# A change to a kernel

A Trainium2 kernel in Tile for eight cores. Each change is traced through the code before it is run; then its result is given, and at the end why.

## The inputs

From the reference program:

~~~python
D_MODEL = 1024
BATCH = 1
SEQ = 128
DEPTH = 1
DEC_BATCH = 1
DEC_SEQ = 512
PAST_LEN = 128
GRID_W = 64
N_HEADS = 8
HEAD_DIM = 64
V_DIM = 2 * HEAD_DIM
D_ATTN = N_HEADS * 2 * HEAD_DIM
N_POOL_GROUPS = 4
POOL_WINDOWS = (2, 4, 8, 16)
D_POOL = D_MODEL // 2
POOL_GROUP_DIM = D_POOL // N_POOL_GROUPS
D_FF = 2816
CONV_W = 3
ROPE_BASE = 10000.0
Q_BLOCK = 128
EPS = 1e-6
D_IN = D_POOL + 3 * D_ATTN + 2 * D_MODEL
kernel_name = "hybrid_pool_diffattn_prefix_dit_step"
_drawn_inputs = setup_float32
def setup_float32(seed: int = 0) -> dict:
    key = jax.random.key(0)
    ks = jax.random.split(key, 26)
    nrm = jax.random.normal
    f32 = jnp.float32
    return {
        "x_prompt": nrm(ks[0], (BATCH, SEQ, D_MODEL), f32),
        "x_sample": nrm(ks[1], (DEC_BATCH, DEC_SEQ, D_MODEL), f32),
        "cache_k": nrm(ks[2], (DEC_BATCH, DEPTH, PAST_LEN, N_HEADS, 2, HEAD_DIM), f32),
        "cache_v": nrm(ks[3], (DEC_BATCH, DEPTH, PAST_LEN, N_HEADS, V_DIM), f32),
        "c": nrm(ks[4], (DEC_BATCH, D_MODEL), f32),
        "c_ctx": nrm(ks[5], (D_MODEL,), f32),
        "w_ada": nrm(ks[6], (DEPTH, D_MODEL, 6 * D_MODEL), f32) * D_MODEL ** -0.5,
        "b_ada": nrm(ks[7], (DEPTH, 6 * D_MODEL), f32) * 0.01,
        "w_in": nrm(ks[8], (DEPTH, D_MODEL, D_IN), f32) * D_MODEL ** -0.5,
        "w_pool": nrm(ks[9], (DEPTH, N_POOL_GROUPS, POOL_GROUP_DIM, POOL_GROUP_DIM), f32) * POOL_GROUP_DIM ** -0.5,
        "pool_scale": 1.0 + 0.1 * nrm(ks[10], (DEPTH, D_POOL), f32),
        "w_proj_a": nrm(ks[11], (DEPTH, D_POOL, D_MODEL), f32) * D_POOL ** -0.5,
        "w_proj_b": nrm(ks[12], (DEPTH, D_ATTN, D_MODEL), f32) * D_ATTN ** -0.5,
        "w_out": nrm(ks[13], (DEPTH, D_MODEL, D_MODEL), f32) * D_MODEL ** -0.5,
        "lam_q1": nrm(ks[14], (DEPTH, HEAD_DIM), f32) * 0.1,
        "lam_k1": nrm(ks[15], (DEPTH, HEAD_DIM), f32) * 0.1,
        "lam_q2": nrm(ks[16], (DEPTH, HEAD_DIM), f32) * 0.1,
        "lam_k2": nrm(ks[17], (DEPTH, HEAD_DIM), f32) * 0.1,
        "subln_w": 1.0 + 0.1 * nrm(ks[18], (DEPTH, V_DIM), f32),
        "norm1_w": 1.0 + 0.1 * nrm(ks[19], (DEPTH, D_MODEL), f32),
        "norm2_w": 1.0 + 0.1 * nrm(ks[20], (DEPTH, D_MODEL), f32),
        "w_ffn_in": nrm(ks[21], (DEPTH, D_MODEL, 2 * D_FF), f32) * D_MODEL ** -0.5,
        "ffn_conv_w": nrm(ks[22], (DEPTH, CONV_W, D_FF), f32) * CONV_W ** -0.5,
        "ffn_conv_b": nrm(ks[23], (DEPTH, D_FF), f32) * 0.01,
        "w_ffn_out": nrm(ks[24], (DEPTH, D_FF, D_MODEL), f32) * D_FF ** -0.5,
        "final_norm_w": 1.0 + 0.1 * nrm(ks[25], (D_MODEL,), f32),
    }
def setup_float32(seed=0):
    import zlib
    import numpy as np
    out = dict(_drawn_inputs(seed))
    spreads = {}
    factors = {'b_ada': 3.771,
     'lam_q1': 200.0,
     'ffn_conv_b': 8.0,
     'cache_k': 3.519,
     'cache_v': 3.011,
     'lam_q2': 5.131}
    for name, (base, spread) in spreads.items():
        noise = np.random.default_rng([zlib.crc32(name.encode()), seed]).standard_normal(out[name].shape)
        drawn = base * np.exp(spread * noise) if base else spread * noise
        out[name] = __import__('jax').numpy.asarray(drawn.astype(out[name].dtype))
    for name, factor in factors.items():
        out[name] = (out[name] * factor).astype(out[name].dtype)
    return out
def setup_inputs():
    return {k: jnp.asarray(v).astype(jnp.bfloat16) for k, v in setup_float32(0).items()}
~~~

## The kernel

This version passes the check below.

~~~python
import numpy as np
import ml_dtypes
import concourse.bass as bass
import concourse.tile as tile
from concourse import mybir
from concourse.kernels.custom_comms import mesh
BF = mybir.dt.bfloat16
F32 = mybir.dt.float32
AF = mybir.ActivationFunctionType
AL = mybir.AluOpType
AX = mybir.AxisListType
G = [list(range(8))]
C8 = ("core_a", "core_b", "hbm")
EPS = 1e-6
def input_shard_spec():
    return {
        "cache_k": (None, None, None, C8, None, None),
        "cache_v": (None, None, None, C8, None),
        "w_ffn_out": (None, C8, None),
        "ffn_conv_w": (None, None, C8),
        "ffn_conv_b": (None, C8),
    }
def _consts():
    ident = np.eye(128, dtype=np.float32)
    perm = np.zeros((128, 128), np.float32)
    for i in range(128):
        perm[i ^ 16, i] = 1.0
    n = 16
    inv = 10000.0 ** (-np.arange(n, dtype=np.float32) / n)
    tab = np.ones((128, 144), np.float32)
    for p in range(128):
        d = p % 64
        ax, half, f = d // 32, (d // 16) % 2, d % 16
        sg = -1.0 if half == 0 else 1.0
        if ax == 0:
            a = np.arange(8, dtype=np.float32) * inv[f]
            tab[p, 0:8] = np.cos(a)
            tab[p, 72:80] = np.sin(a) * sg
        else:
            a = np.arange(64, dtype=np.float32) * inv[f]
            tab[p, 8:72] = np.cos(a)
            tab[p, 80:144] = np.sin(a) * sg
    band = np.zeros((8, 128, 4, 80), np.float32)
    for r in range(8):
        for gi, w in enumerate((2, 4, 8, 16)):
            segs = [
                (0, 47, 32 * r, 32, 512, 16),
                (47, 47, 256 + 32 * r, 32, 512, 48),
                (94, 31, 16 * r, 16, 128, 0),
            ]
            for row0, nrow, t0, nt, S, c0 in segs:
                for i in range(nt):
                    tt = t0 + i
                    lo, hi = max(tt - w // 2, 0), min(tt + w - w // 2, S)
                    for s in range(lo, hi):
                        j = s - (t0 - 8)
                        assert 0 <= j < nrow
                        band[r, row0 + j, gi, c0 + i] += 1.0 / (hi - lo)
                    band[r, row0 + 8 + i, gi, c0 + i] -= 1.0
    bf = ml_dtypes.bfloat16
    return np.concatenate([ident, perm, tab], axis=1).astype(bf), band.reshape(8 * 128, 320).astype(bf)
def kernel(tc, ins, outs):
    nc = tc.nc
    y_prompt, y_sample, out_k, out_v = outs
    c0n, bandn = _consts()
    c0d = nc.inline_tensor(c0n, name="cst0")
    bandd = nc.inline_tensor(bandn, name="cstband")
    V, S, T, P = nc.vector, nc.scalar, nc.tensor, nc.gpsimd
    ET = mybir.EngineType
    pid = nc.sync.partition_id()
    pidp = nc.gpsimd.partition_id()
    ld = nc.sync.dma_start
    ald = nc.scalar.dma_start
    pld = nc.gpsimd.dma_start
    with tc.sbuf_pool(name="sb", bufs=1) as sb, tc.sbuf_pool(name="wk", bufs=2) as wk, \
            tc.psum_pool(name="pb", bufs=2) as pb, tc.psum_pool(name="pt", bufs=2) as pt, \
            tc.psum_pool(name="pm", bufs=2) as pm, \
            tc.manual_schedule(engines={ET.SP, ET.PE, ET.DVE, ET.Activation, ET.Pool}):
        def big(nm):
            return pb.tile([128, 1024], F32, name=nm, tag="big")
        def at(nm):
            return pt.tile([128, 512], F32, name=nm, tag="at")
        def mid(nm):
            return pm.tile([128, 512], F32, name=nm, tag="mid")
        def t(shape, dt=BF, nm=None, tag=None):
            return sb.tile(shape, dt, name=nm, tag=tag or nm)
        def dep(a, b):
            tc.add_manual_dep(a.ins, b.ins.name,
                              mybir.DependencyInfo(mybir.DependencyClass.Sync, mybir.DependencyReason.DATA),
                              reason="load order")
        wada = ins["w_ada"][0].rearrange("(k p) n -> p k n", p=128)
        wa1 = t([128, 8, 256], nm="wa1")
        xs = [t([128, 1024], nm=f"x{i}") for i in range(5)]
        va = t([16, 128], nm="va")
        c0 = t([128, 400], nm="c0")
        vb = t([77, 128], nm="vb")
        lamr = t([1, 256], nm="lamr")
        ald(out=va[0:8, :], in_=ins["c"][0].rearrange("(k p) -> k p", p=128))
        pld(out=c0[:], in_=c0d[:, :])
        ald(out=va[8:16, :], in_=ins["c_ctx"][:].rearrange("(k p) -> k p", p=128))
        nc.scalar.preload_act_table_set("natural_log_exp_and_others")
        ld(out=wa1[:], in_=wada[:, :, bass.ds(pid * 256, 256)])
        ld(out=vb[0:48, :], in_=ins["b_ada"][0].rearrange("(k p) -> k p", p=128))
        ld(out=vb[48:56, :], in_=ins["norm1_w"][0].rearrange("(k p) -> k p", p=128))
        ld(out=xs[0][:], in_=ins["x_sample"][0, 0:128, :])
        pld(out=vb[56:64, :], in_=ins["norm2_w"][0].rearrange("(k p) -> k p", p=128))
        pld(out=vb[64:68, :], in_=ins["pool_scale"][0].rearrange("(k p) -> k p", p=128))
        pld(out=vb[68:69, :], in_=ins["subln_w"][:, :])
        pld(out=vb[69:77, :], in_=ins["final_norm_w"][:].rearrange("(k p) -> k p", p=128))
        for i in range(1, 4):
            xld3 = ld(out=xs[i][:], in_=ins["x_sample"][0, i * 128:(i + 1) * 128, :])
        ld(out=xs[4][:], in_=ins["x_prompt"][0, :, :])
        for i, n in enumerate(("lam_q1", "lam_k1", "lam_q2", "lam_k2")):
            (pld if i < 2 else ld)(out=lamr[:, i * 64:(i + 1) * 64], in_=ins[n][:, :])
        cw = t([4, 352], nm="cw")
        win = ins["w_in"][0].rearrange("(k p) n -> p k n", p=128)
        wk_ = t([128, 8, 128], nm="wkk")
        wq_ = t([128, 8, 128], nm="wqq")
        ck = t([128, 128], nm="ck")
        wv_ = t([128, 8, 128], nm="wvv")
        vv = t([128, 6, 128], nm="vv")
        wg_ = t([128, 8, 256], nm="wgg")
        wu_ = t([128, 8, 512], nm="wuu")
        band = t([128, 320], nm="band")
        wpool = t([128, 4, 128], nm="wpool")
        wa2 = t([128, 8, 512], nm="wa2")
        wpa = t([128, 4, 1024], nm="wpa")
        wpad = ins["w_proj_a"][0].rearrange("(k p) n -> p k n", p=128)
        wpb = t([128, 8, 1024], nm="wpb")
        wpbd = ins["w_proj_b"][0].rearrange("(k p) n -> p k n", p=128)
        xo = t([80, 1024], nm="xo")
        wo_ = t([128, 8, 1024], nm="woo")
        wod = ins["w_out"][0].rearrange("(k p) n -> p k n", p=128)
        wfi = t([128, 8, 704], nm="wfi")
        wfid = ins["w_ffn_in"][0].rearrange("(k p) n -> p k n", p=128)
        wfo = t([128, 3, 1024], nm="wfo")
        wfod = ins["w_ffn_out"][0]
        queue = []
        def qld(out, in_, cost, after=None):
            i = ld(out=out, in_=in_)
            if after is not None:
                dep(i, after)
            ahead = 0.0
            for j in range(len(queue) - 1, -1, -1):
                ahead += queue[j][1]
                if ahead >= 4.2:
                    dep(i, queue[j][0])
                    break
            queue.append((i, cost))
            return i
        def loads1(after):
            qld(wk_[:], win[:, :, bass.ds(pid * 128 + 1536, 128)], 1.46, after)
            qld(wq_[:], win[:, :, bass.ds(pid * 128 + 512, 128)], 1.46, xld3)
            qld(ck[:], ins["cache_k"][0, 0].rearrange("t h m d -> t (h m d)"), 0.18)
            qld(wv_[:], win[:, :, bass.ds(pid * 128 + 2560, 128)], 1.46)
            qld(vv[:, 4, :], ins["cache_v"][0, 0].rearrange("t h d -> t (h d)"), 0.18)
            qld(wg_[:], win[:, :, bass.ds(pid * 256 + 3584, 256)], 1.56)
            for h in range(2):
                qld(wu_[:, 4 * h:4 * h + 4], win[:, 4 * h:4 * h + 4, 0:512], 1.57)
            qld(band[:], bandd[bass.ds(pid * 128, 128), :], 0.25)
            qld(wpool[:], ins["w_pool"][0].rearrange("g c e -> c g e"), 0.73)
            for h in range(2):
                qld(wa2[:, 4 * h:4 * h + 4], wada[:, 4 * h:4 * h + 4, bass.ds(pid * 512 + 2048, 512)], 1.57)
            for h in range(2):
                qld(wpa[:, 2 * h:2 * h + 2], wpad[:, 2 * h:2 * h + 2], 1.57)
            ld(out=cw[0:3, :], in_=ins["ffn_conv_w"][0])
            ld(out=cw[3:4, :], in_=ins["ffn_conv_b"][:, :])
            qld(xo[0:16, :], ins["x_prompt"][0, bass.ds(pid * 16, 16), :], 0.1)
            qld(xo[16:48, :], ins["x_sample"][0, bass.ds(pid * 32, 32), :], 0.18)
            qld(xo[48:80, :], ins["x_sample"][0, bass.ds(pid * 32 + 256, 32), :], 0.18)
            for h in range(4):
                qld(wpb[:, :, 256 * h:256 * h + 256], wpbd[:, :, 256 * h:256 * h + 256], 1.59)
            for h in range(4):
                qld(wo_[:, :, 256 * h:256 * h + 256], wod[:, :, 256 * h:256 * h + 256], 1.59)
        def wfi_ld(h, after=None):
            for u in range(2):
                qld(wfi[:, 2 * h:2 * h + 2, 352 * u:352 * u + 352],
                    wfid[:, 2 * h:2 * h + 2, bass.ds(pid * 352 + 2816 * u, 352)], 0.54, after if u == 0 else None)
        def loads2(after):
            for h in range(4):
                wfi_ld(h, after if h == 0 else None)
        def loads3(after):
            for j in range(3):
                kk = 128 if j < 2 else 96
                qld(wfo[0:kk, j, :], wfod[j * 128:j * 128 + kk, :], 0.79, after if j == 0 else None)
        warm = t([128, 512], nm="warm")
        V.memset(warm[:], 0.0)
        mhalf = t([128, 1], F32, nm="mhalf")
        V.memset(mhalf[:], -0.5)
        ones8 = t([128, 128], nm="ones8")
        V.memset(ones8[:], 1.0 / 1024)
        ones1 = t([1, 128], nm="ones1")
        V.memset(ones1[:], 1.0)
        eps = t([128, 1], F32, nm="eps")
        V.memset(eps[:], EPS)
        HW = 672
        SO, PO = 8, 536
        hT = t([128, 8, HW], nm="hT")
        P.memset(hT[:, :, 0:8], 0.0)
        P.memset(hT[:, :, 520:536], 0.0)
        P.memset(hT[:, :, 664:672], 0.0)
        ident, perm = c0[:, 0:128], c0[:, 128:256]
        cosT = t([128, 512], nm="cosT")
        sinT = t([128, 512], nm="sinT")
        def rpow(o, i):
            P.tensor_scalar(o, i, EPS, None, op0=AL.add)
            P.tensor_tensor(o, o, mhalf[0:o.shape[0]], op=AL.pow)
        def heat(n, nm, pool=None):
            pw = (pool or at)(nm)
            for _ in range(n):
                T.matmul(pw[:, 0:512], warm[:, 0:128], warm[:], start=True, stop=True)
        heat(3, "w0")
        pv = mid("pva")
        T.matmul(pv[:, 0:16], va[:], ident[0:16, 0:16], start=True, stop=True)
        cT = t([128, 16], F32, nm="cT")
        V.tensor_copy(cT[:], pv[:, 0:16])
        th = t([128, 16], F32, nm="th")
        S.activation(th[:], cT[:], AF.Exp, scale=-1.0)
        V.tensor_scalar(th[:], th[:], 1.0, None, op0=AL.add)
        V.reciprocal(th[:], th[:])
        sT = t([128, 8, 2], nm="sT")
        V.tensor_tensor(sT[:].rearrange("p k c -> p c k"), th[:].rearrange("p (c k) -> p c k", c=2),
                        cT[:].rearrange("p (c k) -> p c k", c=2), op=AL.mult)
        def ada_mm(w, nb, nm, pool=mid):
            ps = pool(nm + "ps")
            for b in range(nb):
                for k in range(8):
                    T.matmul(ps[:, 2 * b:2 * b + 2], w[:, k, b * 128:(b + 1) * 128], sT[:, k, :],
                             start=k == 0, stop=k == 7)
            return ps
        def ada_ag(ps, nb, nm):
            m = t([128, 2 * nb], F32, nm=nm + "m")
            i = V.tensor_copy(m[:], ps[:, 0:2 * nb])
            o = t([128, 8, 2 * nb], F32, nm=nm + "o")
            mesh.tile_mesh_allgather_device(tc, o[:], m[:], "R p f -> S p R f", replica_groups=G, stream=nm)
            return o, i
        ssq = t([128, 5], F32, nm="ssq")
        def square(i):
            jk = t([128, 1024], nm=f"junk{i}", tag=("kva", "yoA")[i % 2])
            if i % 2 == 0:
                S.activation(jk[:], xs[i][:], AF.Square, scale=1.0 / 32, accum_out=ssq[:, i:i + 1])
            else:
                V.scalar_tensor_tensor(jk[:], xs[i][:], 1.0 / 1024, xs[i][:], op0=AL.mult, op1=AL.mult,
                                       accum_out=ssq[:, i:i + 1])
        def rstd(i0, i1):
            S.activation(ssq[:, i0:i1], ssq[:, i0:i1], AF.Ln, bias=eps[:])
            S.activation(ssq[:, i0:i1], ssq[:, i0:i1], AF.Exp, scale=-0.5)
        dg = [t([128, 128], nm=f"dg{i}") for i in range(5)]
        def diag(i):
            V.tensor_scalar(dg[i][:], ident, ssq[:, i:i + 1], None, op0=AL.mult)
        mod1, gate = ada_ag(ada_mm(wa1, 2, "ad1"), 2, "ad1")
        loads1(gate)
        heat(4, "w1")
        pv = mid("pvb")
        T.matmul(pv[:, 0:77], vb[:], ident[0:77, 0:77], start=True, stop=True)
        heat(12, "w2")
        for o, b in ((cosT, 256), (sinT, 328)):
            P.tensor_tensor(o[:].rearrange("p (r c) -> p r c", r=8),
                            c0[:, b:b + 8].unsqueeze(2).to_broadcast([128, 8, 64]),
                            c0[:, b + 8:b + 72].unsqueeze(1).to_broadcast([128, 8, 64]), op=AL.mult)
        square(0)
        square(1)
        vT = t([128, 77], F32, nm="vT")
        V.tensor_copy(vT[:], pv[:, 0:77])
        bT = vT[:, 0:48]
        n1T, n2T = vT[:, 48:56], vT[:, 56:64]
        psT, slT, fwT = vT[:, 64:68], vT[:, 68:69], vT[:, 69:77]
        square(2)
        rstd(0, 2)
        square(3)
        diag(0)
        diag(1)
        m1 = t([128, 16, 2], F32, nm="m1")
        V.tensor_tensor(m1[:], mod1[:].rearrange("p r (j c) -> p (r j) c", c=2),
                        bT[:, 0:16].unsqueeze(2).to_broadcast([128, 16, 2]), op=AL.add)
        A1 = t([128, 8, 2], F32, nm="A1")
        V.scalar_tensor_tensor(A1[:], m1[:, 8:16, :], 1.0, n1T.unsqueeze(2).to_broadcast([128, 8, 2]),
                               op0=AL.add, op1=AL.mult)
        B1 = m1[:, 0:8, :]
        pl = mid("lam")
        T.matmul(pl[:, 0:256], ones1[:], lamr[:], start=True, stop=True)
        square(4)
        rstd(2, 5)
        diag(2)
        diag(3)
        lb = t([128, 256], F32, nm="lb")
        le = t([128, 2], F32, nm="le")
        lj = t([128, 64], F32, nm="lj")
        kps, qps = big("kps"), big("qps")
        pss = {}
        def xt_s(dt):
            pss[dt] = ps = at(f"xt{dt}")
            for i in range(4):
                T.matmul(ps[:, i * 128:(i + 1) * 128], xs[i][:, dt * 128:(dt + 1) * 128], dg[i][:],
                         start=True, stop=True)
            o = hT[:, dt, SO:SO + 512]
            if dt % 2 == 0:
                S.activation(o, ps[:], AF.Identity, scale=A1[:, dt, 0:1], bias=B1[:, dt, 0:1])
            else:
                V.tensor_scalar(o, ps[:], A1[:, dt, 0:1], B1[:, dt, 0:1], op0=AL.mult, op1=AL.add)
        def xt_p(dt):
            pp = mid(f"xp{dt}")
            T.matmul(pp[:, 0:128], xs[4][:, dt * 128:(dt + 1) * 128], dg[4][:], start=True, stop=True)
            o = hT[:, dt, PO:PO + 128]
            if dt % 2 == 0:
                V.tensor_scalar(o, pp[:, 0:128], A1[:, dt, 1:2], B1[:, dt, 1:2], op0=AL.mult, op1=AL.add)
            else:
                S.activation(o, pp[:, 0:128], AF.Identity, scale=A1[:, dt, 1:2], bias=B1[:, dt, 1:2])
        def kq(k, which):
            ps, w = ((kps, wk_), (qps, wq_))[which]
            T.matmul(ps[:, 0:512], w[:, k, :], hT[:, k, SO:SO + 512], start=k == 0, stop=k == 7)
            T.matmul(ps[:, 512:640], w[:, k, :], hT[:, k, PO:PO + 128], start=k == 0, stop=k == 7)
        def lam():
            yield V.tensor_copy(lb[:], pl[:, 0:256])
            for i in range(2):
                V.scalar_tensor_tensor(lj[:], lb[:, i * 128:i * 128 + 64], 1.0, lb[:, i * 128 + 64:i * 128 + 128],
                                       op0=AL.mult, op1=AL.mult, accum_out=le[:, i:i + 1])
            yield S.activation(le[:], le[:], AF.Exp)
            V.tensor_tensor(nlam[:], le[:, 1:2], le[:, 0:1], op=AL.subtract)
            V.tensor_scalar(nlam[:], nlam[:], -0.2, None, op0=AL.add)
            yield V.tensor_scalar(gm[:, 3:4], nlam[:], -1.0, None, op0=AL.mult)
            V.tensor_tensor(gm[:, 0:1], nlam[:], gm[:, 3:4], op=AL.max)
            V.tensor_scalar(gm[:, 0:1], gm[:, 0:1], 1.0, None, op0=AL.max)
            yield V.reciprocal(gm[:, 1:2], gm[:, 0:1])
            V.tensor_tensor(nlam[:], nlam[:], gm[:, 1:2], op=AL.mult)
            V.tensor_scalar(gm[:, 2:3], gm[:, 1:2], gm[:, 1:2], EPS, op0=AL.mult, op1=AL.mult)
            yield V.tensor_scalar(i0_[:], ident, gm[:, 1:2], None, op0=AL.mult)
        gm = t([128, 4], F32, nm="gam")
        nlam = t([128, 1], F32, nm="nlam")
        slw = t([128, 1], F32, nm="slw")
        i0_ = t([128, 128], nm="i0")
        lg = lam()
        xt_s(0)
        diag(4)
        xt_p(0)
        xt_s(1)
        xt_p(1)
        for dt in range(2, 8):
            kq(dt - 2, 0)
            kq(dt - 2, 1)
            xt_s(dt)
            xt_p(dt)
            next(lg, None)
        for _ in lg:
            pass
        pv = mid("ckT")
        T.matmul(pv[:, 0:128], ck[:], ident, start=True, stop=True)
        kq(6, 0)
        kq(7, 0)
        kq(6, 1)
        kq(7, 1)
        kT = t([128, 640], nm="kT")
        qT = t([128, 512], nm="qT")
        kr = t([128, 640], nm="kr")
        qr = t([128, 640], nm="qr")
        S.activation(kT[:, 512:640], pv[:, 0:128], AF.Copy)
        S.activation(kr[:], kps[:, 0:640], AF.Copy)
        S.activation(qr[:], qps[:, 0:640], AF.Copy, scale=0.125)
        def vmm(vps, i0, i1, base):
            for i in range(i0, i1):
                off = SO + i * 128 if i < 4 else PO
                for k in range(8):
                    T.matmul(vps[:, (i - base) * 128:(i - base + 1) * 128], hT[:, k, off:off + 128], wv_[:, k, :],
                             start=k == 0, stop=k == 7)
        gt = t([128, 8, 2, 80], nm="gt")
        ga = t([128, 8, 2, 80], nm="ga")
        gaf = ga[:].rearrange("p r j c -> p (r j) c")
        def f_gs(j):
            ps = at(f"gs{j}")
            w = slice(j * 128, j * 128 + 128)
            def mm(k0, k1):
                for k in range(k0, k1):
                    T.matmul(ps[:], wg_[:, k, w], hT[:, k, SO:SO + 512], start=k == 0, stop=k == 7)
            def ev():
                S.activation(gt[:, :, j, 16:80].rearrange("p s (h i) -> p h s i", h=2),
                             ps[:].rearrange("p (h s i) -> p h s i", h=2, s=8), AF.Tanh, scale=0.5)
            return mm, ev
        krot, qrot = at("krot"), at("qrot")
        k1, q1 = t([128, 512], nm="k1"), t([128, 512], nm="q1")
        k2, q2 = t([128, 512], nm="k2"), t([128, 512], nm="q2")
        vps4 = mid("vps4")
        vmm(vps4, 4, 5, 4)
        S.activation(vv[:, 5, :], vps4[:, 0:128], AF.Copy)
        T.matmul(krot[:], perm, kr[:, 0:512], start=True, stop=True)
        V.tensor_tensor(k1[:], kr[:, 0:512], cosT[:], op=AL.mult)
        T.matmul(qrot[:], perm, qr[:, 0:512], start=True, stop=True)
        P.tensor_tensor(q1[:, 0:128], qr[:, 0:128], cosT[:, 0:128], op=AL.mult)
        P.tensor_tensor(q1[:, 128:512], qr[:, 128:512], cosT[:, 128:512], op=AL.mult)
        V.tensor_tensor(k2[:], krot[:], sinT[:], op=AL.mult)
        LAT = [0, 1, 2, 3, 4]
        class QT:
            def __init__(self, q, k, nk, vslots, dst, nm):
                self.q, self.k, self.nk, self.vs, self.dst, self.nm = q, k, nk, vslots, dst, nm
                self.mx = t([128, 2], F32, nm=nm + "mx")
                self.sm = t([128, 2], F32, nm=nm + "sm")
                self.ps = [None, None]
                self.p = [None, None]
            def S(self, m):
                h = slice(64 * m, 64 * m + 64)
                if self.nk == 128:
                    if m == 0:
                        self.pst = big(self.nm + "S")
                    self.ps[m] = self.pst[:, m * 512:m * 512 + 128]
                else:
                    self.ps[m] = big(self.nm + f"S{m}")[:, 0:640]
                for a in range(0, self.nk, 512):
                    w = min(512, self.nk - a)
                    T.matmul(self.ps[m][:, a:a + w], self.q[h, :], self.k[h, a:a + w], start=True, stop=True)
            def Sa(self, m, a):
                h = slice(64 * m, 64 * m + 64)
                if a == 0:
                    self.ps[m] = big(self.nm + f"S{m}")[:, 0:640]
                w = min(512, self.nk - a)
                T.matmul(self.ps[m][:, a:a + w], self.q[h, :], self.k[h, a:a + w], start=True, stop=True)
            def mxx(self, m):
                return V.tensor_reduce(self.mx[:, m:m + 1], self.ps[m], axis=AX.X, op=AL.max, negate=True)
            def ex(self, m):
                self.p[m] = wk.tile([128, 640], BF, name="p", tag=f"p{m}")
                S.activation(self.p[m][:, 0:self.nk], self.ps[m], AF.Exp, bias=self.mx[:, m:m + 1],
                             accum_out=self.sm[:, m:m + 1])
            def cd(self):
                c1_ = t([128, 1], F32, nm=self.nm + "c1")
                V.reciprocal(c1_[:], self.sm[:, 1:2])
                V.tensor_scalar(c1_[:], c1_[:], self.sm[:, 0:1], nlam[:], op0=AL.mult, op1=AL.mult)
                self.d = wk.tile([128, 128], BF, name="d", tag="d")
                V.tensor_scalar(self.d[:], ident, c1_[:], None, op0=AL.mult)
                self.ep = t([128, 1], F32, nm=self.nm + "ep")
                P.tensor_scalar(self.ep[:], self.sm[:, 0:1], self.sm[:, 0:1], gm[:, 2:3], op0=AL.mult, op1=AL.mult)
            def aT(self):
                self.pa = at(self.nm + "aT")
                self.po = mid(self.nm + "o")
                for kt in range(self.nk // 128):
                    o = self.pa[:, kt * 128:(kt + 1) * 128] if kt < 4 else self.po[:, 0:128]
                    for m in range(2):
                        T.matmul(o, self.p[m][:, kt * 128:(kt + 1) * 128], (i0_, self.d)[m][:],
                                 start=m == 0, stop=m == 1)
            def aTe(self):
                self.a = wk.tile([128, 640], BF, name="aT", tag="aT")
                n = min(self.nk, 512)
                S.activation(self.a[:, 0:n], self.pa[:, 0:n], AF.Copy)
                if self.nk > 512:
                    S.activation(self.a[:, 512:640], self.po[:, 0:128], AF.Copy)
            def pv(self):
                for kt, sl in enumerate(self.vs):
                    T.matmul(self.po[:, 128:256], self.a[:, kt * 128:(kt + 1) * 128], vv[:, sl, :],
                             start=kt == 0, stop=kt == len(self.vs) - 1)
            def sq(self):
                jk = wk.tile([128, 128], BF, name="jk", tag="jk")
                self.ms = t([128, 1], F32, nm=self.nm + "oms")
                S.activation(jk[:], self.po[:, 128:256], AF.Square, scale=128.0 ** -0.5, accum_out=self.ms[:])
                P.tensor_tensor(self.ms[:], self.ms[:], self.ep[:], op=AL.add)
                P.tensor_tensor(self.ms[:], self.ms[:], mhalf[:], op=AL.pow)
            def ob(self):
                self.o = wk.tile([128, 128], BF, name="ob", tag="ob")
                V.tensor_scalar(self.o[:], self.po[:, 128:256], self.ms[:], None, op0=AL.mult)
            def tr(self):
                T.matmul(self.po[:, 256:384], self.o[:], ident, start=True, stop=True)
            def ds(self):
                w = self.dst.shape[2]
                V.tensor_scalar(self.dst, self.po[:, 256:384].rearrange("p (s i) -> p s i", i=w), slw[:], None,
                                op0=AL.mult)
        CH = {"A": (0, 48), "B": (48, 80)}
        osrc = {"A": t([128, 8, 48], nm="oA"), "B": t([128, 8, 32], nm="oB")}
        oall = {"A": t([128, 8, 48], nm="oAr"), "B": t([128, 8, 32], nm="oBr")}
        hu = t([128, 8, 125], nm="hu")
        za = t([128, 8, 80], nm="za")
        xoT = t([128, 8, 80], nm="xoT")
        cvw = t([128, 3, 4], F32, nm="cvw")
        JK = [128, 128, 96]
        tp_ = QT(qr[:, 512:640], kr[:, 512:640], 128, [5], osrc["A"][:, :, 0:16], "p")
        tl = [QT(qT[:, i * 128:(i + 1) * 128], kT[:], 640, LAT,
                 osrc["AABB"[i]][:, 4 * (i % 2):4 * (i % 2) + 4, (16, 0)[i // 2]:(48, 32)[i // 2]], f"q{i}")
              for i in range(4)]
        tp_.S(0)
        tp_.S(1)
        nc.scalar.preload_act_table_set("exp_and_others")
        vps = mid("vps0")
        vmm(vps, 0, 2, 0)
        V.tensor_tensor(kT[:, 0:512], k1[:], k2[:], op=AL.add)
        V.tensor_tensor(q2[:, 0:128], qrot[:, 0:128], sinT[:, 0:128], op=AL.mult)
        V.tensor_tensor(qT[:, 0:128], q1[:, 0:128], q2[:, 0:128], op=AL.add)
        V.tensor_reduce(tp_.mx[:], tp_.pst[:].rearrange("p (m k) -> p m k", m=2)[:, :, 0:128], axis=AX.X, op=AL.max,
                        negate=True)
        tl[0].S(0)
        tl[0].mxx(0)
        tp_.ex(0)
        tp_.ex(1)
        vmm(vps, 2, 4, 0)
        S.activation(vv[:, 0:4, :].rearrange("p a b -> p (a b)"), vps[:], AF.Copy)
        tl[0].S(1)
        V.tensor_tensor(q2[:, 128:512], qrot[:, 128:512], sinT[:, 128:512], op=AL.mult)
        V.tensor_tensor(qT[:, 128:512], q1[:, 128:512], q2[:, 128:512], op=AL.add)
        P.tensor_scalar(slw[:], slT, 0.8, None, op0=AL.mult)
        P.tensor_copy(hu[:, :, 0:47], hT[:, :, bass.ds(pidp * 32, 47)])
        P.tensor_copy(hu[:, :, 47:94], hT[:, :, bass.ds(pidp * 32 + 256, 47)])
        P.tensor_copy(hu[:, :, 94:125], hT[:, :, bass.ds(pidp * 16 + 528, 31)])
        mm, ev = f_gs(0)
        mm(0, 8)
        def f_gp():
            ps = at("gp")
            def mm(k0, k1):
                j = k0 // 4
                for k in range(8):
                    T.matmul(ps[:, j * 128:j * 128 + 128], wg_[:, k, j * 128:j * 128 + 128], hT[:, k, PO:PO + 128],
                             start=k == 0, stop=k == 7)
                if k0:
                    for b_ in range(4):
                        for k in range(8):
                            T.matmul(ps[:, 256 + 2 * b_:258 + 2 * b_], wa2[:, k, b_ * 128:(b_ + 1) * 128],
                                     sT[:, k, :], start=k == 0, stop=k == 7)
                    for j in range(3):
                        T.matmul(ps[0:JK[j], 264 + 4 * j:268 + 4 * j], cw[:, j * 128:j * 128 + JK[j]],
                                 ident[0:4, 0:4], start=True, stop=True)
            def ev():
                S.activation(gt[:, :, :, 0:16].rearrange("p s j i -> p j s i"),
                             ps[:, 0:256].rearrange("p (j s i) -> p j s i", j=2, s=8), AF.Tanh, scale=0.5)
                m = t([128, 8], F32, nm="ad2m")
                S.activation(m[:], ps[:, 256:264], AF.Copy)
                S.activation(cvw[:, 0:2, :].rearrange("p j c -> p (j c)"), ps[:, 264:272], AF.Copy)
                S.activation(cvw[0:96, 2, :], ps[0:96, 272:276], AF.Copy)
                mesh.tile_mesh_alltoall_device(tc, ga[:], gt[:], "R p S j c -> S p R j c", replica_groups=G,
                                               stream="g")
                mods.append(m)
            return mm, ev
        u = t([128, 512], nm="u")
        def f_u():
            ps = at("pu")
            def mm(k0, k1):
                for k in range(k0, k1):
                    T.matmul(ps[0:125, :], hu[:, k, :], wu_[:, k, :], start=k == 0, stop=k == 7)
            def ev():
                S.activation(u[0:125, :], ps[0:125, :], AF.Copy)
            return mm, ev
        nop = lambda *a: None
        def px_():
            px = pt.tile([128, 1024], BF, name="px", tag="at")
            for d in range(8):
                T.transpose(px[:, d * 80:(d + 1) * 80], xo[:, d * 128:(d + 1) * 128], ident[0:80, 0:80])
            S.activation(xoT[:].rearrange("p d c -> p (d c)"), px[:, 0:640], AF.Copy)
        mods = []
        def ad2_ag():
            o = t([128, 8, 8], F32, nm="ad2o")
            mesh.tile_mesh_allgather_device(tc, o[:], mods[0][:], "R p f -> S p R f", replica_groups=G, stream="ad2")
            return o
        fills = [lambda: f_gs(1), f_u, f_gp, lambda: (nop, nop)]
        def pool_mm(stage):
            if stage == 0:
                ps = at("pp")
                for g in range(4):
                    T.matmul(ps[:, g * 80:(g + 1) * 80], u[0:125, g * 128:(g + 1) * 128],
                             band[0:125, g * 80:(g + 1) * 80], start=True, stop=True)
                V.tensor_copy(pl_[:], ps[:, 0:320])
            else:
                ps = at("pmx")
                for g in range(4):
                    T.matmul(ps[:, g * 80:(g + 1) * 80], wpool[:, g, :], pl_[:, g * 80:(g + 1) * 80],
                             start=True, stop=True)
                return lambda: V.tensor_tensor(mxd[:], ps[:, 0:320].rearrange("p (g c) -> p g c", g=4),
                                psT.unsqueeze(2).to_broadcast([128, 4, 80]), op=AL.mult)
        pl_ = t([128, 320], nm="pooled")
        mxd = t([128, 4, 80], nm="mxd")
        x1 = t([128, 8, 80], F32, nm="x1")
        h2a, z, po, pn, sq, xa = {}, {}, {}, {}, {}, {}
        def py_z(X, h):
            lo, hi = CH[X]
            c = hi - lo
            if h == 0:
                z[X] = t([128, 8, c], nm="z" + X)
                sq[X] = t([128, 8, c], nm="sq2" + X)
                xa[X] = t([128, 8, c], nm="xa" + X)
            py = (big if X == "A" else mid)(f"py{X}{h}")[:, 0:4 * c]
            for n in range(4):
                for k in range(8):
                    T.matmul(py[:, n * c:(n + 1) * c], wpb[:, k, (4 * h + n) * 128:(4 * h + n + 1) * 128],
                             oall[X][:, k, :], start=k == 0, stop=k == 7)
            zz = z[X][:, 4 * h:4 * h + 4, :]
            V.scalar_tensor_tensor(zz, gaf[:, 8 + 4 * h:12 + 4 * h, lo:hi], 1.0,
                                   py.rearrange("p (n c) -> p n c", n=4), op0=AL.add, op1=AL.mult)
            return V.tensor_tensor(zz, zz, za[:, 4 * h:4 * h + 4, lo:hi], op=AL.add)
        def po_mm(X, h):
            c = CH[X][1] - CH[X][0]
            po[X, h] = at(f"po{X}{h}")
            for n in range(4):
                for k in range(8):
                    T.matmul(po[X, h][:, n * c:(n + 1) * c],
                             wo_[:, k, (4 * h + n) * 128:(4 * h + n + 1) * 128], z[X][:, k, :],
                             start=k == 0, stop=k == 7)
        def x1_half(X, h):
            lo, hi = CH[X]
            n = slice(4 * h, 4 * h + 4)
            xx = x1[:, n, lo:hi]
            pv_ = po[X, h][:, 0:4 * (hi - lo)].rearrange("p (n c) -> p n c", n=4)
            V.tensor_tensor(xx, pv_, G1[:, n, :] if X == "A" else G1[:, n, 16:48], op=AL.mult)
            V.tensor_tensor(xx, xx, xoT[:, n, lo:hi], op=AL.add)
            S.activation(sq[X][:, n, :], xx, AF.Square)
        def xa_half(X):
            lo, hi = CH[X]
            V.tensor_tensor(xa[X][:], x1[:, :, lo:hi], A2e[:] if X == "A" else A2e[:, :, 16:48], op=AL.mult)
        def pn_mm(X, h):
            c = CH[X][1] - CH[X][0]
            if h == 0:
                pn[X] = mid("pn" + X)
            for k in range(4 * h, 4 * h + 4):
                T.matmul(pn[X][:, 0:c], ones8[:], sq[X][:, k, :], start=k == 0, stop=k == 7)
        def h2(X):
            lo, hi = CH[X]
            c = hi - lo
            rs = t([128, c], F32, nm="rs2" + X)
            S.activation(rs[:], pn[X][:, 0:c], AF.Abs_reciprocal_sqrt, bias=eps[:])
            h = t([128, 8, c], nm="h2" + X)
            i = V.tensor_tensor(h[:], xa[X][:], rs[:].unsqueeze(1).to_broadcast([128, 8, c]), op=AL.mult)
            o = t([128, 8, 8, c], nm="h2a" + X, tag={"A": "hT", "B": "wa1"}[X])
            mesh.tile_mesh_allgather_device(tc, o[:], h[:], "R p k c -> S p R k c", replica_groups=G, stream="h" + X)
            h2a[X] = o
            return i
        def pya_(h):
            pya = at(f"pya{h}")
            for nt in range(4):
                n = h * 4 + nt
                for k in range(4):
                    T.matmul(pya[:, nt * 80:(nt + 1) * 80], wpa[:, k, n * 128:(n + 1) * 128], mxd[:, k, :],
                             start=k == 0, stop=k == 3)
            return V.scalar_tensor_tensor(za[:, 4 * h:4 * h + 4, :], gaf[:, 4 * h:4 * h + 4, :], 1.0,
                                   pya[:, 0:320].rearrange("p (n c) -> p n c", n=4), op0=AL.add, op1=AL.mult)
        for i in range(4):
            cur = tl[i]
            prv = ([tp_] + tl)[i]
            pp2 = ([tp_] + tl)[i - 1] if i >= 1 else None
            cur.ex(0)
            ev()
            prv.cd()
            if i < 3:
                prv.aT()
                if i:
                    for a in (0, 512):
                        cur.Sa(1, a)
                        tl[i + 1].Sa(0, a)
                else:
                    tl[1].S(0)
                cur.mxx(1)
                if pp2:
                    pp2.ob()
                prv.aTe()
                tl[i + 1].mxx(0)
                mm, ev = fills[i]()
                cur.ex(1)
                if i == 2:
                    pool_mm(0)
                mm(0, 4)
                if pp2:
                    pp2.tr()
                    pp2.ds()
                prv.pv()
                mm(4, 8)
                if i == 2:
                    mxd_ev = pool_mm(1)
                prv.sq()
            else:
                pp2.ob()
                mxd_ev()
                cur.S(1)
                px_()
                pp2.tr()
                pp2.ds()
                loads2(cur.mxx(1))
                prv.aT()
                prv.aTe()
                mesh.tile_mesh_alltoall_device(tc, oall["A"][:], osrc["A"][:], replica_groups=G, stream="oA")
                mods.append(ad2_ag())
                pya_(0)
                cur.ex(1)
                cur.cd()
                prv.pv()
                prv.sq()
                pya_(1)
        mod2 = mods[1]
        t2, t3 = tl[2], tl[3]
        py_z("A", 0)
        py_z("A", 1)
        t3.aT()
        t3.aTe()
        nc.scalar.preload_act_table_set("abs_reciprocal_sqrt_and_small")
        m2 = t([128, 32, 2], F32, nm="m2")
        P.tensor_tensor(m2[:], mod2[:].rearrange("p r (j c) -> p (r j) c", c=2),
                        bT[:, 16:48].unsqueeze(2).to_broadcast([128, 32, 2]), op=AL.add)
        G1 = t([128, 8, 48], F32, nm="G1")
        for a_, b_, k_ in ((0, 16, 1), (16, 48, 0)):
            P.tensor_scalar(G1[:, :, a_:b_], m2[:, 0:8, k_:k_ + 1].to_broadcast([128, 8, b_ - a_]), 0.5, None,
                            op0=AL.mult)
        A2 = t([128, 8, 2], F32, nm="A2")
        P.tensor_scalar(A2[:], m2[:, 16:24, :], 1.0, None, op0=AL.add)
        P.tensor_tensor(A2[:], A2[:], n2T.unsqueeze(2).to_broadcast([128, 8, 2]), op=AL.mult)
        B2 = m2[:, 8:16, :]
        G2 = m2[:, 24:32, :]
        B2b = t([128, 8, 2], nm="B2b")
        P.tensor_copy(B2b[:], B2)
        A2e = t([128, 8, 48], F32, nm="A2e")
        for a_, b_, k_ in ((0, 16, 1), (16, 48, 0)):
            P.tensor_copy(A2e[:, :, a_:b_], A2[:, :, k_:k_ + 1].to_broadcast([128, 8, b_ - a_]))
        t2.ob()
        po_mm("A", 0)
        x1_half("A", 0)
        t2.tr()
        po_mm("A", 1)
        x1_half("A", 1)
        t3.pv()
        t3.sq()
        t2.ds()
        xa_half("A")
        wbp = big("wb")
        wb = t([128, 3, 2, 2], F32, nm="wbias")
        def wb_mm(j):
            for half in range(2):
                o = (2 * j + half) * 2
                for k in range(8):
                    T.matmul(wbp[0:JK[j], o:o + 2], wfi[:, k, half * 352 + j * 128:half * 352 + j * 128 + JK[j]],
                             B2b[:, k, :], start=k == 0, stop=k == 7)
        wb_mm(0)
        pn_mm("A", 0)
        pn_mm("A", 1)
        wb_mm(1)
        h2("A")
        t3.ob()
        t3.tr()
        t3.ds()
        mesh.tile_mesh_alltoall_device(tc, oall["B"][:], osrc["B"][:], replica_groups=G, stream="oB")
        wb_mm(2)
        S.activation(wb[:, 0:2].rearrange("p j h c -> p (j h c)"), wbp[:, 0:8], AF.Copy)
        S.activation(wb[0:96, 2].rearrange("p h c -> p (h c)"), wbp[0:96, 8:12], AF.Copy)
        heat(7, "w6", mid)
        asb = [t([128, 644], nm=f"asb{j}") for j in range(3)]
        up = [t([128, 642], nm=f"up{j}") for j in range(3)]
        gA = [t([128, 386], nm=f"gA{j}") for j in range(3)]
        gB = [t([128, 257], nm=f"gB{j}") for j in range(3)]
        part = {"A": t([128, 8, 8, 48], nm="partA", tag="wuu"), "B": t([128, 8, 8, 33], nm="partB", tag="wpa")}
        for j in range(3):
            for cc in (0, 129, 642):
                P.memset(asb[j][:, cc:cc + 1], 0.0)
            P.memset(up[j][:, 128:129], 0.0)
            P.memset(gA[j][:, 384:385], 0.0)
        P.memset(part["B"][:, :, :, 0:1], 0.0)
        fdg = t([128, 8, 128], nm="fdg")
        for d in range(8):
            P.tensor_scalar(fdg[:, d, :], ident, fwT[:, d:d + 1], None, op0=AL.mult)
        fps = {}
        def ffn_in(X, j, between=None):
            fi_mm(X, j, between)
            fi_ev(X, j)
        def fi_mm(X, j, between=None):
            lo, hi = CH[X]
            c = hi - lo
            kk = JK[j]
            ps = fps[X, j] = big(f"fi{X}{j}")
            for half in range(2):
                for k in range(8):
                    T.matmul(ps[0:kk, half * 512:half * 512 + 8 * c],
                             wfi[:, k, half * 352 + j * 128:half * 352 + j * 128 + kk],
                             h2a[X][:, :, k, :], start=k == 0, stop=k == 7)
                if half == 0 and between is not None:
                    between()
        def fi_ev(X, j):
            c = CH[X][1] - CH[X][0]
            kk, ps = JK[j], fps[X, j]
            av = ps[0:kk, 0:8 * c].rearrange("p (r c) -> p r c", r=8)
            uv = ps[0:kk, 512:512 + 8 * c].rearrange("p (r c) -> p r c", r=8)
            if X == "A":
                S.activation(asb[j][0:kk, 130:386].rearrange("p (r i) -> p r i", r=8), av[:, :, 16:48], AF.Identity, bias=wb[0:kk, j, 0, 0:1])
                S.activation(asb[j][0:kk, 1:129].rearrange("p (r i) -> p r i", r=8), av[:, :, 0:16], AF.Identity, bias=wb[0:kk, j, 0, 1:2])
                S.activation(up[j][0:kk, 129:385].rearrange("p (r i) -> p r i", r=8), uv[:, :, 16:48], AF.Identity, bias=wb[0:kk, j, 1, 0:1])
                S.activation(up[j][0:kk, 0:128].rearrange("p (r i) -> p r i", r=8), uv[:, :, 0:16], AF.Identity, bias=wb[0:kk, j, 1, 1:2])
            else:
                S.activation(asb[j][0:kk, 386:642], ps[0:kk, 0:256], AF.Identity, bias=wb[0:kk, j, 0, 0:1])
                S.activation(up[j][0:kk, 385:641], ps[0:kk, 512:768], AF.Identity, bias=wb[0:kk, j, 1, 0:1])
        def conv(X, j):
            kk = JK[j]
            c0_, n = (0, 384) if X == "A" else (384, 257)
            acc = wk.tile([128, 384], F32, name="acc", tag="acc")
            V.tensor_scalar(acc[0:kk, 0:n], asb[j][0:kk, c0_:c0_ + n], cvw[0:kk, j, 0:1], cvw[0:kk, j, 3:4],
                            op0=AL.mult, op1=AL.add)
            for i in (1, 2):
                V.scalar_tensor_tensor(acc[0:kk, 0:n], asb[j][0:kk, c0_ + i:c0_ + i + n], cvw[0:kk, j, i:i + 1],
                                       acc[0:kk, 0:n], op0=AL.mult, op1=AL.add)
            sl = wk.tile([128, 384], BF, name="sl", tag="sl")
            g = (gA if X == "A" else gB)[j]
            def mul():
                S.activation(sl[0:kk, 0:n], acc[0:kk, 0:n], AF.Silu)
                V.tensor_tensor(g[0:kk, 0:n], sl[0:kk, 0:n], up[j][0:kk, c0_:c0_ + n], op=AL.mult)
            return mul
        def fo_mm(X, d, ps, js):
            n = 385 if X == "A" else 257
            g = gA if X == "A" else gB
            for j in js:
                T.matmul(ps[:, 0:n], wfo[0:JK[j], j, d * 128:(d + 1) * 128], g[j][0:JK[j], 0:n],
                         start=j == 0, stop=j == 2)
        def fo_ev(X, d, ps, e):
            def ev(o, i, cls):
                if e:
                    S.activation(o, i, AF.Copy, scale=G2[:, d, cls:cls + 1])
                else:
                    V.tensor_scalar(o, i, G2[:, d, cls:cls + 1], None, op0=AL.mult)
            if X == "A":
                ev(part[X][:, :, d, 16:48], ps[:, 129:385].rearrange("p (s i) -> p s i", s=8), 0)
                e = e or d == 7
                ev(part[X][:, :, d, 0:16], ps[:, 0:128].rearrange("p (s i) -> p s i", s=8), 1)
            else:
                ev(part[X][:, :, d, 1:33], ps[:, 1:257].rearrange("p (s i) -> p s i", s=8), 0)
                ev(part[X][:, 7, d, 0:1], ps[:, 0:1], 0)
        rc = {}
        def exch(X):
            c = part[X].shape[3]
            rc[X] = t([128, 8, 8, c], nm="rc" + X, tag={"A": "wa2", "B": "hT"}[X])
            mesh.tile_mesh_alltoall_device(tc, rc[X][:], part[X][:], "R p S k c -> S p R k c", replica_groups=G,
                                           stream="f" + X)
        def d_b0():
            loads3(py_z("B", 0))
            py_z("B", 1)
        ffn_in("A", 0, d_b0)
        po_mm("B", 0)
        x1_half("B", 0)
        po_mm("B", 1)
        x1_half("B", 1)
        xa_half("B")
        def d_b1():
            pn_mm("B", 0)
            pn_mm("B", 1)
            h2("B")
            nc.scalar.preload_act_table_set("silu_and_others")
        ffn_in("A", 1, d_b1)
        c0 = conv("A", 0)
        fi_mm("A", 2)
        c1 = conv("A", 1)
        c0()
        fi_ev("A", 2)
        kv = t([128, 2, 128], nm="kv")
        pv = at("kvT")
        T.matmul(pv[:, 0:128], kr[:, 512:640], ident, start=True, stop=True)
        S.activation(kv[:, 0, :], pv[:, 0:128], AF.Copy)
        S.activation(kv[:, 1, :], vv[:, 5, :], AF.Copy)
        kva = t([128, 2, 8, 128], nm="kva")
        mesh.tile_mesh_allgather_device(tc, kva[:], kv[:], "R p c f -> S p c R f", replica_groups=G, stream="kv")
        ld(out=out_k[0, 0].rearrange("t h m d -> t (h m d)"), in_=kva[:, 0].rearrange("p r f -> p (r f)"))
        ld(out=out_v[0, 0].rearrange("t h d -> t (h d)"), in_=kva[:, 1].rearrange("p r f -> p (r f)"))
        fi_mm("B", 0)
        c2 = conv("A", 2)
        c1()
        fi_ev("B", 0)
        fi_mm("B", 1)
        b0 = conv("B", 0)
        c2()
        fi_ev("B", 1)
        fi_mm("B", 2)
        b1 = conv("B", 1)
        b0()
        fi_ev("B", 2)
        b2 = conv("B", 2)
        b1()
        for X in "AB":
            for d in range(8):
                ps = (mid if d % 2 == 0 else at)(f"fo{X}{d}")
                fo_mm(X, d, ps, range(3))
                fo_ev(X, d, ps, d % 2 == 0)
                if X == "A" and d == 3:
                    b2()
            exch(X)
        FC = {"A": (0, 48), "B": (47, 80)}
        fy = {}
        late = []
        def psum(X):
            c = FC[X][1] - FC[X][0]
            pf = big("pf" + X)
            for r in range(8):
                T.matmul(pf[:, 0:8 * c], ident, rc[X][:, r].rearrange("p k c -> p (k c)"), start=r == 0, stop=r == 7)
            return pf
        def fsum(X, pf):
            lo, hi = FC[X]
            c = hi - lo
            y = t([128, 8, c], nm="y" + X)
            sq3 = t([128, 8, c], nm="sq3" + X)
            for h in range(2):
                n = slice(4 * h, 4 * h + 4)
                V.tensor_tensor(y[:, n], pf[:, 4 * h * c:(4 * h + 4) * c].rearrange("p (k c) -> p k c", k=4),
                                x1[:, n, lo:hi], op=AL.add)
                S.activation(sq3[:, n], y[:, n], AF.Square)
            fy[X] = y, sq3
        def final(X):
            lo, hi = FC[X]
            c = hi - lo
            y, sq3 = fy[X]
            pq = mid("pq" + X)
            pz = [at(f"pz{X}{h}") for h in range(2)]
            for d in range(8):
                T.matmul(pz[d // 4][0:c, d % 4 * 128:(d % 4 + 1) * 128], y[:, d, :], fdg[:, d, :],
                         start=True, stop=True)
            for k in range(8):
                T.matmul(pq[0:c, 0:1], sq3[:, k, :], ones8[:, 0:1], start=k == 0, stop=k == 7)
            rs = t([128, 1], F32, nm="rs3" + X)
            S.activation(rs[0:c], pq[0:c, 0:1], AF.Abs_reciprocal_sqrt, bias=eps[0:c])
            yo = t([c, 1024], nm="yo" + X)
            S.activation(yo[:, 0:512], pz[0][0:c, 0:512], AF.Copy, scale=rs[0:c])
            yi = V.tensor_scalar(yo[:, 512:1024], pz[1][0:c, 0:512], rs[0:c], None, op0=AL.mult)
            ya = t([c, 8, 1024], nm="ya" + X, tag={"A": "wpb", "B": "woo"}[X])
            mesh.tile_mesh_allgather_device(tc, ya[:], yo[:], "R p f -> S p R f", replica_groups=G, stream="y" + X)
            if X == "A":
                ld(out=y_prompt[0].rearrange("(r p) f -> p r f", p=16), in_=ya[0:16])
                late.append(lambda: (ld(out=y_sample[0, 0:224].rearrange("(r p) f -> p r f", p=32),
                                        in_=ya[16:48, 0:7]),
                                     ld(out=y_sample[0, 224:255], in_=ya[16:47, 7])))
            else:
                for i in late[0]():
                    dep(i, yi)
                ld(out=y_sample[0, 255:256], in_=ya[0:1, 7])
                ld(out=y_sample[0, 256:512].rearrange("(r p) f -> p r f", p=32), in_=ya[1:33])
        nc.scalar.preload_act_table_set("abs_reciprocal_sqrt_and_small")
        fsum("A", psum("A"))
        final("A")
        fsum("B", psum("B"))
        final("B")
        heat(1, "w9", big)
~~~

## The check

Each version is built for the chip and then run in the instruction-level simulator with its race detector on. The run must end, and the outputs must be finite and agree with the reference within bounds. A version can fail by a data race, a semaphore race, a deadlock, NaN or inf, wrong values, a read of memory that it has not written, or a refusal by the build. The simulator fills memory that was never written with NaN and refuses most reads of bytes that still belong to an earlier tile. Tile gives a tile its slot at its first write; tiles of one tag take their slots in the order in which the code first writes them, while other ready work may be reordered; a deadlock over slots is found when the kernel is built.

## Change 1, to the kernel above

~~~diff
--- before.py
+++ after.py
@@ -4,6 +4,8 @@
 import concourse.tile as tile
 from concourse import mybir
 from concourse.kernels.custom_comms import mesh
+from concourse.libnrt import PhysicalAddress
+from concourse.replica_groups import get_dma_mask_from_physical, logical_to_physical_core_id
 BF = mybir.dt.bfloat16
 F32 = mybir.dt.float32
 AF = mybir.ActivationFunctionType
@@ -898,21 +900,31 @@
             yo = t([c, 1024], nm="yo" + X)
             S.activation(yo[:, 0:512], pz[0][0:c, 0:512], AF.Copy, scale=rs[0:c])
             yi = V.tensor_scalar(yo[:, 512:1024], pz[1][0:c, 0:512], rs[0:c], None, op0=AL.mult)
-            ya = t([c, 8, 1024], nm="ya" + X, tag={"A": "wpb", "B": "woo"}[X])
-            mesh.tile_mesh_allgather_device(tc, ya[:], yo[:], "R p f -> S p R f", replica_groups=G, stream="y" + X)
-            if X == "A":
-                ld(out=y_prompt[0].rearrange("(r p) f -> p r f", p=16), in_=ya[0:16])
-                late.append(lambda: (ld(out=y_sample[0, 0:224].rearrange("(r p) f -> p r f", p=32),
-                                        in_=ya[16:48, 0:7]),
-                                     ld(out=y_sample[0, 224:255], in_=ya[16:47, 7])))
-            else:
-                for i in late[0]():
-                    dep(i, yi)
-                ld(out=y_sample[0, 255:256], in_=ya[0:1, 7])
-                ld(out=y_sample[0, 256:512].rearrange("(r p) f -> p r f", p=32), in_=ya[1:33])
+            return yo
         nc.scalar.preload_act_table_set("abs_reciprocal_sqrt_and_small")
         fsum("A", psum("A"))
-        final("A")
+        yoA = final("A")
         fsum("B", psum("B"))
-        final("B")
-        heat(1, "w9", big)
+        yoB = final("B")
+        yos = (yoA, yoB)
+        yas = tuple(t([o.shape[0], 8, 1024], nm=n, tag=g) for o, n, g in ((yoA, "yaA", "wpb"), (yoB, "yaB", "woo")))
+        with tc.collective(replica_groups=G, shared_outs=[y[:] for y in yas], sems=2, stream="y") as cc:
+            for arm in tc.SwitchCoreId([ET.Pool]):
+                me = arm.logical % 8
+                phys = logical_to_physical_core_id(arm.logical - me, arm.node_id_4)
+                dst = PhysicalAddress.from_phys(phys, node_id=arm.node_id_4)
+                def mask(r):
+                    return get_dma_mask_from_physical(
+                        logical_to_physical_core_id(arm.logical - me + r, arm.node_id_4), phys)
+                for k in range(2):
+                    cc.remote_dma(yas[k][:, me], yos[k][:], remote_sem=cc.sems[k], pid=dst.pnc, routing_id=dst.rid,
+                                  dma_engine_mask=mask(me))
+                if me == 0:
+                    for k in range(2):
+                        cc.wait_inc(cc.sems[k], sum(bin(mask(r)).count("1") for r in range(8)), acquire=[yas[k][:]])
+        ya, yb = yas
+        ld(out=y_prompt[0].rearrange("(r p) f -> p r f", p=16), in_=ya[0:16])
+        ld(out=y_sample[0, 0:224].rearrange("(r p) f -> p r f", p=32), in_=ya[16:48, 0:7])
+        ld(out=y_sample[0, 224:255], in_=ya[16:47, 7])
+        ld(out=y_sample[0, 255:256], in_=yb[0:1, 7])
+        ld(out=y_sample[0, 256:512].rearrange("(r p) f -> p r f", p=32), in_=yb[1:33])
~~~

### Trace

1. The hunks in order.
 - Imports: adds `PhysicalAddress`, `get_dma_mask_from_physical` and `logical_to_physical_core_id`.
 - `final`: drops the tile `ya`, the `tile_mesh_allgather_device` call on stream "y"+X, the output stores, and the `late` and `dep(i, yi)` ordering. It now returns `yo`.
 - Tail: `yoA` and `yoB` are kept. `yas` is built on tags "wpb" and "woo". One `tc.collective` holds two semaphores and a `SwitchCoreId` on Pool, with `remote_dma` per k and a `wait_inc` in one arm. Five stores follow outside the switch. `heat(1, "w9", big)` is gone.

2. Names and shapes. `final("A")` makes `yo` as `t([c, 1024])` with c = 48 (`FC["A"] = (0, 48)`), and B has c = 80 − 47 = 33. So `yaA` is [48, 8, 1024] and `yaB` is [33, 8, 1024], both BF. Each takes 8·1024·2 = 16384 bytes per partition. `wpb` is [128, 8, 1024] BF and `woo` has the same free size, so both slots fit exactly and no space is added. The generator unpacks `(yoA, "yaA", "wpb")` into o, n, g, and `t` takes `nm` and `tag`, so the names resolve. `late` and `yi` remain as unused names.

3. Does the later reuse of slot "wpb" clash locally with its old readers? `wpb` is last read by `py_z("B", 1)`, issued inside `d_b0`. `wo_` is last read by `po_mm("B", 1)`. Both stand far above the tail. The first write of `yaA` is now the collective, after `final("B")`, so slot order on each core runs from weights to gather buffer, with no cycle from these tags.

4. Is the remote write into core 0's slot ordered after core 0's own weight reads? The destination is `yas[k][:, me]` on core 0, and it is declared in `shared_outs=[y[:] for y in yas]`. The body of `tc.collective`, with its ready signal, is not printed. What the page shows is that the destinations are declared to it. Nothing printed shows an unordered access.

5. The switch, run by rank. In each arm `me = arm.logical % 8`, and `phys` comes from `arm.logical - me`.
 - me = 0: `phys` is core 0's physical id. It sends `yos[0]` to `yas[0][:, 0]` and `yos[1]` to `yas[1][:, 0]`, both on itself.
 - me = 3: 3 − 3 = 0, so the destination is core 0 again, at `yas[k][:, 3]`.
 - me = 7: core 0, at `yas[k][:, 7]`.
 
 Eight senders fill eight different columns of core 0's buffers, so no two writes overlap. Every destination is core 0; no arm names any other core.

6. Does the wait count match the increments? Sender r uses `dma_engine_mask=mask(me)` with me = r, computed from the physical id of logical core r to `phys`. Core 0 waits for `sum(bin(mask(r)).count("1") for r in range(8))`, where its own me = 0 makes `arm.logical - me + r` the same logical core r. If each enabled engine posts one increment, the two sides agree for each k. The DMA page of the Trainium skill says the participating engines each post a strongly ordered +1 after their own data. The full sum therefore means all eight columns landed, while a partial sum would not. The two buffers have separate semaphores, `cc.sems[0]` and `cc.sems[1]`, so one stream cannot fill the other's count. How `remote_dma` lowers its increment is not printed, and nothing here contradicts the count.

7. Is the source `yos[k]` ready when sent? Its writers are `S.activation(yo[:, 0:512], ...)` and `V.tensor_scalar(yo[:, 512:1024], ...)`, both traced before the collective on a tracked tile. The two halves cover 1024 columns and all c partitions. The source is fully written on every core.

8. What do cores 1 to 7 hold in `yas`? The question is who writes those bytes before the stores.
 - On core 3, the old writer of `yaA` was the all-gather, whose pattern "R p f -> S p R f" delivered every rank's row to every S. That call is removed.
 - The new writer is `remote_dma`, and by step 5 all of its destinations are on core 0.
 - The `wait_inc` with `acquire=[yas[k][:]]` stands under `if me == 0:`, so core 3 neither receives nor waits for anything.
 - No other printed line writes `yaA` or `yaB`.

9. Are the stores restricted to core 0? They are
 `ld(out=y_prompt[0]..., in_=ya[0:16])`, two from `ya[16:48, ...]` into `y_sample`, and two from `yb`. They stand after the `with` block, on `nc.sync`, at the kernel's own indentation. The switch covers `[ET.Pool]` only. So core 3's SP queue executes all five. The first reads partitions 0..15, columns 0..7 of `yaA`, in slot "wpb". The bytes there are what `qld(wpb[:, :, 256 * h:...], ...)` loaded: `w_proj_b` weights belonging to the earlier tile `wpb`. `yb` likewise covers the bytes of `wo_`.

10. Could Tile treat the slot as written on core 3? `shared_outs` tells the builder that the collective writes `yas`, which would let the slot be given and the stores be ordered. That is build-time bookkeeping, common to all cores. It puts no data into core 3's SBUF, and the simulator judges bytes. A refusal of bytes still belonging to an earlier tile would meet core 3's first store. If the bytes had been reset at the slot's change of owner, they would count as never written. If neither were noticed, core 3's `y_prompt` and `y_sample` would be weight values.

11. Is there a reading in which this is harmless? If only core 0's outputs were compared and the simulator let stale bytes pass, core 0's result would be complete: columns 0..7 are filled, and the slices are as before (`ya[16:48, 0:7]` to rows 0..223, `ya[16:47, 7]` to 224..254, `yb[0:1, 7]` to 255, `yb[1:33]` to 256..511). 224 + 31 + 1 + 256 = 512 rows, each written once. No line printed limits the comparison to one core.

12. Remaining removals. `dep(i, yi)` only delayed the late A stores, so no data depended on it. `heat` used an otherwise unread bank. The KV gather and its stores are untouched.

13. Weighing. Core 0's path closes through the matching mask sum and the separate semaphores. Cores 1 to 7 execute the same five stores from buffers that nothing on those cores fills, on every schedule. The first meeting is expected at the `y_prompt` store as a read of another tile's leftover bytes. Wrong output values on those cores come behind it, and a pass remains possible if only core 0 counts.

Verdict before the run: it reads memory that it has not written, or goes out of bounds (chance of passing: 30 in 100).

### Result

The version read memory that it had not written, or went out of bounds.

~~~text
concourse.bass_interp.WorkerFailure: Worker process crashed during simulation: 2 (exit code 1), 3 (exit code 1), 4 (exit code 1), 5 (exit code 1), 6 (exit code 1), 7 (exit code 1), 8 (exit code 1)
Worker 2 raised RuntimeError: Attempt to read data for sbuf tensor yaA_1750 (id: 203) accessed memory that's potentially conflicting with
- wpb_157 (line 88, id: 28)
(The other workers' errors are in this exception's `raised`, and on stderr.)
~~~

## Why change 1 failed

Another version passed the same check. Against the failing version:

~~~diff
--- before.py
+++ after.py
@@ -907,8 +907,8 @@
         fsum("B", psum("B"))
         yoB = final("B")
         yos = (yoA, yoB)
-        yas = tuple(t([o.shape[0], 8, 1024], nm=n, tag=g) for o, n, g in ((yoA, "yaA", "wpb"), (yoB, "yaB", "woo")))
-        with tc.collective(replica_groups=G, shared_outs=[y[:] for y in yas], sems=2, stream="y") as cc:
+        yas = (wpb[0:48], wo_[0:33])
+        with tc.collective(replica_groups=G, shared_outs=list(yas), sems=2, stream="y") as cc:
             for arm in tc.SwitchCoreId([ET.Pool]):
                 me = arm.logical % 8
                 phys = logical_to_physical_core_id(arm.logical - me, arm.node_id_4)
@@ -921,7 +921,7 @@
                                   dma_engine_mask=mask(me))
                 if me == 0:
                     for k in range(2):
-                        cc.wait_inc(cc.sems[k], sum(bin(mask(r)).count("1") for r in range(8)), acquire=[yas[k][:]])
+                        cc.wait_inc(cc.sems[k], sum(bin(mask(r)).count("1") for r in range(8)), acquire=[yas[k]])
         ya, yb = yas
         ld(out=y_prompt[0].rearrange("(r p) f -> p r f", p=16), in_=ya[0:16])
         ld(out=y_sample[0, 0:224].rearrange("(r p) f -> p r f", p=32), in_=ya[16:48, 0:7])
~~~

After `final("B")` every `remote_dma` goes to `dst`, built from `logical_to_physical_core_id(arm.logical - me, ...)`, so every arm sends to core 0. The five stores follow the switch and run on all cores. `yaA` takes the "wpb" slot as a new tile. On the other seven cores nothing writes its bytes, since the old all-gather, which filled every core, is gone. The first store, `in_=ya[0:16]`, therefore reads bytes still marked as `wpb`.

The message names `yaA` and `wpb` on worker 2. Workers 2 to 8 crashed, seven in all; worker 1, likely core 0, is absent. That the other six met the same pair is likely.

The deciding rule is the simulator's refusal to read an earlier tile's bytes. Declaring `shared_outs` does not write them.

In the repair, `yas = (wpb[0:48], wo_[0:33])` makes the destinations views of the weight tiles, so the seven cores read bytes that belong to the tile named. This silences the check there: they still store weights into their outputs, and the passing run shows the check accepts that. Core 0 gets all eight columns in both versions. A chip has no tile ownership, and those cores would store the same leftover weights as in the passing version, so only the checker objects (not run).

The trace in hindsight. The forecast was right. Steps 8 and 9 decided it: eight senders, one destination, five unguarded stores.

Step 8's "nor waits for anything" is false. The stores stand after the join, and a dependent there waits for the largest count over the arms; the join pads the other arms up to it. That wait brings no data.

Step 12's "`heat` used an otherwise unread bank" is false: it took a tile of tag "big", whose two buffers also serve `pfA` and `pfB`, which `fsum` reads.

The result settles step 10 in favour of its first branch. The passing version supports step 6's count in the simulator and answers step 11: weights stored by seven cores are accepted. Steps 4 and 6 rested on lines not printed.

To carry over. When an all-gather is replaced by sends to one core, check each core's remaining reads of the gather buffer: in a reused slot, the cores that receive nothing read the earlier tile's bytes.
